# A change to a kernel

A Trainium2 kernel in raw Bass. Each change is traced through the code before it is run; then its result is given, and at the end why.

## The inputs

From the reference program:

~~~python
D_MODEL = 2048
BATCH = 1
SEQ = 512
DEPTH = 2
CHUNK = 64
EPS = 1e-6
NUM_BUCKETS = 32
MAX_DISTANCE = 1024
N_ATTN_HEADS = 16
A_HEADS = N_ATTN_HEADS
A_KV_HEADS = 4
A_HEAD_DIM = D_MODEL // 32
A_WIDTH = A_HEADS * A_HEAD_DIM
A_KV_WIDTH = A_KV_HEADS * A_HEAD_DIM
A_WINDOW = 128
B_HEADS = 4
B_QK_DIM = D_MODEL // 16
B_V_DIM = D_MODEL // 8
B_QK_WIDTH = B_HEADS * B_QK_DIM
B_V_WIDTH = B_HEADS * B_V_DIM
B_CONV = 4
C_HEADS = N_ATTN_HEADS
C_HEAD_DIM = D_MODEL // 16
C_WIDTH = C_HEADS * C_HEAD_DIM
C_LATENT = D_MODEL // 4
C_IDX_HEADS = 8
C_IDX_DIM = D_MODEL // 32
C_TOPK_MAX = 256
C_QUERY_BLOCK = 128
EVEN_WIDTHS = (A_WIDTH, A_KV_WIDTH, A_KV_WIDTH, A_WIDTH,
               B_QK_WIDTH, B_QK_WIDTH, B_V_WIDTH, B_HEADS, B_HEADS, B_V_WIDTH, B_V_WIDTH)
EVEN_IN = sum(EVEN_WIDTHS)
EVEN_OUT = A_WIDTH + B_V_WIDTH
ODD_WIDTHS = (C_WIDTH, C_LATENT, C_IDX_HEADS * C_IDX_DIM, C_IDX_DIM, C_IDX_HEADS, C_WIDTH)
ODD_IN = sum(ODD_WIDTHS)
def setup_inputs(seed: int = 0) -> dict:
    key = jax.random.key(seed)
    ks = jax.random.split(key, 24)
    ne = (DEPTH + 1) // 2
    no = DEPTH // 2
    f32 = jnp.float32
    def nrm(k, shape, scale):
        return jax.random.normal(k, shape, f32) * scale
    def gain(k, shape):
        return 1.0 + 0.02 * jax.random.normal(k, shape, f32)
    return {
        'x': nrm(ks[0], (BATCH, SEQ, D_MODEL), 1.0),
        'rel_bias': nrm(ks[1], (NUM_BUCKETS, N_ATTN_HEADS), 0.3),
        'norm_even': gain(ks[2], (ne, D_MODEL)),
        'w_in_even': nrm(ks[3], (ne, D_MODEL, EVEN_IN), D_MODEL ** -0.5),
        'a_q_norm': gain(ks[4], (ne, A_HEAD_DIM)),
        'a_k_norm': gain(ks[5], (ne, A_HEAD_DIM)),
        'a_sinks': nrm(ks[6], (ne, A_HEADS), 0.5),
        'b_conv_w': nrm(ks[7], (ne, B_CONV, 2 * B_QK_WIDTH), B_CONV ** -0.5),
        'b_conv_b': nrm(ks[8], (ne, 2 * B_QK_WIDTH), 0.02),
        'b_i_bias': nrm(ks[9], (ne, B_HEADS), 0.1),
        'b_f_bias': jnp.linspace(3.0, 6.0, B_HEADS, dtype=f32)[None, :] + nrm(ks[10], (ne, B_HEADS), 0.1),
        'b_out_norm': gain(ks[11], (ne, B_V_WIDTH)),
        'w_out_even': nrm(ks[12], (ne, EVEN_OUT, D_MODEL), EVEN_OUT ** -0.5),
        'norm_odd': gain(ks[13], (no, D_MODEL)),
        'w_in_odd': nrm(ks[14], (no, D_MODEL, ODD_IN), D_MODEL ** -0.5),
        'c_kv_norm': gain(ks[15], (no, C_LATENT)),
        'c_w_uk': nrm(ks[16], (no, C_LATENT, C_HEAD_DIM), C_LATENT ** -0.5),
        'c_w_uv': nrm(ks[17], (no, C_HEADS, C_LATENT, C_HEAD_DIM), C_LATENT ** -0.5),
        'c_q_norm': gain(ks[18], (no, C_HEAD_DIM)),
        'c_k_norm': gain(ks[19], (no, C_HEAD_DIM)),
        'w_out_odd': nrm(ks[20], (no, C_WIDTH, D_MODEL), C_WIDTH ** -0.5),
    }
def setup_inputs(seed=0):
    import zlib
    import numpy as np
    out = dict(_drawn_inputs(seed))
    spreads = {}
    factors = {'norm_even': 4.534,
     'a_q_norm': 8.0,
     'a_k_norm': 8.0,
     'a_sinks': 8.0,
     'b_conv_b': 8.0,
     'b_i_bias': 200.0,
     'b_out_norm': 7.924,
     'norm_odd': 4.739,
     'c_kv_norm': 8.0,
     'c_q_norm': 8.0,
     'c_k_norm': 8.0}
    for name, (base, spread) in spreads.items():
        noise = np.random.default_rng([zlib.crc32(name.encode()), seed]).standard_normal(out[name].shape)
        drawn = base * np.exp(spread * noise) if base else spread * noise
        out[name] = __import__('jax').numpy.asarray(drawn.astype(out[name].dtype))
    for name, factor in factors.items():
        out[name] = (out[name] * factor).astype(out[name].dtype)
    return out
~~~

## The kernel

This version passes the check below. Parts that the changes do not touch are left out, as marked.

~~~python
from contextlib import ExitStack
import numpy as np
import concourse.bass as bass
from concourse import mybir
F32 = mybir.dt.float32
F32R = mybir.dt.float32r
BF16 = mybir.dt.bfloat16
BYTES = {F32: 4, F32R: 4, BF16: 2}
ALU = mybir.AluOpType
ACT = mybir.ActivationFunctionType
AX = mybir.AxisListType.X
P = 128
D = 2048
T = 512
KT = D // P
# ... lines 16 to 21 stand in the diff
A_DIM, A_PAIRS, A_KV = 64, 8, 4
M_HEADS, M_QK, M_V = 4, 128, 256
C_HEADS, C_DIM, C_LAT, C_IH, C_ID, TOPK = 16, 128, 512, 8, 64, 128
LT = C_LAT // P
# ... lines 26 to 34 left out
U0 = Q0 + 1
O0 = U0 + 3
F0 = O0 + 2 * C_HEADS
NPANEL = F0 + KT
NCOL = 0
# ... lines 40 to 50 left out
SINKS = _cols(8 * A_PAIRS)
# ... lines 52 to 58 stand in the diff
    def __init__(self, base, j=0, per=0):
        self.n = base + per * j
        self.slot = base % 2
        self.fills = base // 2 + (per // 2) * j + 1
        self.primed = not isinstance(self.n, int) or self.n >= 2
class OwnSteps:
    def __init__(self, eng, sem):
        self.eng, self.sem, self.base, self.k = eng, sem, 0, 0
    def mark(self, ins):
        ins.then_inc(self.sem, 1)
        self.k += 1
    def settle(self):
        self.eng.wait_ge(self.sem, self.base + self.k)
    def link(self, ins):
        self.mark(ins)
        self.settle()
# ... lines 75 to 80 left out
class Unit:
# ... lines 82 to 91 stand in the diff
            pv = [(b, s + k * P, k) for b, t, h, w, _, _, s in self.blocks for k in range(t + 1)]
        self.pv = pv
# ... lines 94 to 96 left out
        self.bw = 256 if even else T
        self.inv_dim = 1.0 / (A_DIM if even else C_DIM)
EVEN, ODD = Unit(True), Unit(False)
def trunk_program(nc, panels, xT, cols_in, const_src, onehot_in, rel_in, wuk_src, outT):
    x1T = nc.dram_tensor("x1T", (KT, P, T), F32, kind="Internal").ap()
    tab_d = nc.dram_tensor("tab_d", (16, NREL), F32, kind="Internal").ap()
    toep_d = nc.dram_tensor("toep_d", (16, P, T), F32, kind="Internal").ap()
    top = [-(-nc.sbuf_base // 64) * 64]
    def fixed(name, shape, dt=F32):
        size = int(np.prod(shape[1:])) * BYTES[dt]
        t = nc.alloc_sbuf_tensor_at(name, shape, dt, offset=top[0])
        top[0] += -(-size // 32) * 32
        return t
    def zone(start):
        at = [start]
        def place(name, shape, dt=F32):
            size = int(np.prod(shape[1:])) * BYTES[dt]
            t = nc.alloc_sbuf_tensor_at(name, shape, dt, offset=at[0])
            at[0] += -(-size // 32) * 32
            assert at[0] <= nc.sbuf_usable_end, (name, at[0])
            return t
        place.at = at
        return place
    xs_at = top[0]
    xs = fixed("xs", [P, KT, T])
    hh = fixed("hh", [P, KT, T], F32R)
    hl = fixed("hl", [P, KT, T], F32R)
    raw = [fixed(f"raw{i}", [P, KT, P]) for i in range(2)]
    wh = [fixed(f"wh{i}", [P, KT, P], F32R) for i in range(2)]
# ... lines 126 to 132 stand in the diff
    epsc = fixed("epsc", [P, 1])
    rtq = fixed("rtq", [P, 8])
    rq = fixed("rq", [P, 8])
    negm = fixed("negm", [P, 8])
# ... lines 137 to 140 left out
    iwt = fixed("iwt", [P, TT, C_IH])
# ... lines 142 to 151 stand in the diff
    s_at = za.at[0]
    S_a = za("S_a", [P, 8 * 256])
    pt_at = za.at[0]
# ... lines 155 to 162 stand in the diff
    acur = za("acur", [P, TT])
    selcur = za("selcur", [4, P])
    once = za("once", [32, NREL])
    tab = za("tab", [16, NREL])
    rel_sb = za("rel_sb", [NBUCKET, 16])
# ... lines 168 to 173 stand in the diff
    ksq = [zs(f"ksq{i}", [P, T]) for i in range(2)]
    krt = zs("krt", [P, T])
    kn = zs("kn", [P, T])
# ... lines 177 to 180 left out
    cy = zm("cy", [P, T])
# ... lines 182 to 188 stand in the diff
    tho = [zm(f"tho{i}", [P, T]) for i in range(2)]
# ... lines 190 to 198 left out
    zo = zone(region)
    V = zo("V", [P, TT, C_HEADS * C_DIM])
    kk = zo("kk", [P, T])
    q_c = zo("q_c", [P, T])
    zf_c = zo("zf_c", [P, T])
    s_o = zo.at[0]
    S_c = zo("S_c", [P, 1280])
# ... lines 206 to 219 stand in the diff
    ik = zq("ik", [P, T])
# ... lines 221 to 228 left out
    latf = zx("latf", [P, LT, T])
    sc = zx("sc", [P, 1152])
    wuk = zx("wuk", [P, LT, C_DIM])
# ... lines 232 to 238 left out
    SC_AT = {1: 0, 2: 256, 3: 640}
    EOFF = [0, 512, 896, 1152]
    ident = const[:, IDENT:IDENT + P]
    block1 = const[:, BLOCK1:BLOCK1 + P]
    ones = const[:, ONES:ONES + P]
# ... lines 244 to 246 left out
    with ExitStack() as ctx:
        B = [ctx.enter_context(nc.psum_tensor(f"B{i}", [P, T], F32)) for i in range(8)]
        def sem(name):
# ... lines 250 to 258 stand in the diff
        (sq_ok, qss_mm, rtq_ok, lg_mm, bias_in, negm_ok, sk_ok, p_ok, pt_mm, pt_ok, pv_mm, os_ok, oT_mm, cat_ok,
         th_ok) = map(sem, ("sq_ok qss_mm rtq_ok lg_mm bias_in negm_ok sk_ok p_ok pt_mm pt_ok pv_mm os_ok oT_mm "
                            "cat_ok th_ok").split())
        (m_par, m_conv, m_cth, m_qk, m_bc, m_st, m_T, m_E, m_sel, m_P, m_vT, m_vA, m_gth, m_num, m_h, m_hsq, m_ss,
         m_rtk, m_cat, m_em) = map(sem, ("m_par m_conv m_cth m_qk m_bc m_st m_T m_E m_sel m_P m_vT m_vA m_gth m_num m_h "
                                   "m_hsq m_ss m_rtk m_cat m_em").split())
# ... lines 265 to 273 stand in the diff
        dve_own, act_own, pool_own = sem("dve_own"), sem("act_own"), sem("pool_own")
        def u_of(u, j):
            return j if u.even else A_PAIRS + j
# ... lines 277 to 280 left out
        def _(sp):
            def load(pn):
                if pn.primed:
# ... lines 284 to 318 stand in the diff
            pool.dma_start(toep_d, bass.AP(tab_d.tensor, P - 1, [[NREL, 16], [-1, P], [1, T]])).then_inc(toep_out, 16)
            pool.wait_ge(toep_out, 16)
# ... lines 321 to 330 stand in the diff
                for s in range(TT):
                    blk = E[:, EOFF[s]:EOFF[s] + P]
# ... lines 333 to 338 stand in the diff
            pool.wait_ge(m_cat, 2 * M_HEADS)
# ... lines 340 to 342 left out
            def even_out(i, last=False):
                for s in range(2):
# ... lines 345 to 352 left out
                    add = pool.tensor_tensor(ssum[:, :], ssum[:, :], ptmp[:, :], ALU.add)
# ... lines 354 to 356 left out
                even_out(i)
# ... lines 358 to 368 stand in the diff
            dst = sc[:, SC_AT[t]:SC_AT[t] + T]
# ... lines 370 to 378 left out
            pool.wait_ge(lo_done, U0)
            for n in range(U0, O0 + 3):
# ... lines 381 to 389 stand in the diff
            def odd_out(i, last=False):
# ... lines 391 to 402 left out
        @block.tensor
# ... lines 404 to 423 stand in the diff
                                               ident[0:rows_, 0:rows_])
                return last
            def logits(u, j):
                q, sq, k = (None, sq_a, kd) if u.even else (q_c, sq_c, kk)
# ... lines 428 to 432 left out
                last.then_inc(qss_mm, 1)
# ... lines 434 to 447 stand in the diff
                pe.wait_ge(p_ok, u_of(u, j) + 1)
                n = len(u.pv)
                for i, (b, s, _) in enumerate(u.pv):
                    last = nc.tensor.transpose(B[2 + i // 4][:, (i % 4) * P:(i % 4 + 1) * P], S[:, s:s + P], ident)
                    if i % 4 == 3 or i == n - 1:
                        last.then_inc(pt_mm, 1)
            def weighted_values(u, j):
                PT, n = PT_a if u.even else PT_c, len(u.pv)
                for i, (b, _, vt) in enumerate(u.pv):
                    if i % 4 == 0:
                        pe.wait_ge(pt_ok, pt_of(u, j) + i // 4 + 1)
                    if u.even:
                        rhs = vA[:, vt, bass.ds((j // 2) * A_DIM, A_DIM)]
                    else:
                        rhs = V[:, vt, bass.ds(j * C_DIM, C_DIM)]
                    last = mm(B[6][:, b * u.ow:(b + 1) * u.ow], PT[:, i * P:(i + 1) * P], rhs,
                              i == 0 or u.pv[i - 1][0] != b, i == n - 1 or u.pv[i + 1][0] != b)
                last.then_inc(pv_mm, 1)
            def rest_of_unit(u, j):
                return {0: lambda: transpose_weights(u, j), 6: lambda: weighted_values(u, j),
                        12: lambda: outputs(u, j)}
# ... lines 469 to 480 stand in the diff
            main_panel(Panel(0), conv=0)
            main_panel(Panel(1), between={8: sum_squares})
            main_panel(Panel(2))
# ... lines 484 to 489 stand in the diff
            transpose4(B[4], vf[0]).then_inc(vT_mm, 1)
# ... lines 491 to 497 left out
                last.then_inc(acol_mm, 1)
# ... lines 499 to 506 stand in the diff
                main_panel(Panel(base, j, 2))
# ... lines 508 to 588 left out
            pe.wait_ge(lsq_ok, LT)
            for c in range(LT):
# ... lines 591 to 596 stand in the diff
                if g == 0:
# ... lines 598 to 608 stand in the diff
                        mm(dst, lath[:, c, tok], w1[:, c, :], c == 0, False)
# ... lines 610 to 635 stand in the diff
        @block.scalar
        def _(act):
            own = OwnSteps(act, act_own)
            A = nc.scalar.activation
            def split_hi(pn):
                act.wait_ge(raw_in[pn.slot], 16 * pn.fills)
                if pn.primed:
                    act.wait_ge(mm_done, pn.n - 1)
                A(wh[pn.slot][:, :, :], raw[pn.slot][:, :, :], ACT.Copy).then_inc(hi_done, 1)
            def act_hi(k, gain=None):
                A(hh[:, k, :], xs[:, k, :], ACT.Copy, scale=col(gain + k) if gain is not None else 1.0)\
                    .then_inc(h_hi, 1)
            def after_q(u, j, first=False, lookahead=True):
# ... lines 649 to 654 left out
                if u.even:
# ... lines 656 to 662 stand in the diff
                    act.wait_ge(pt_mm, pt_of(u, j) + i + 1)
                    w = min(T, P * len(u.pv) - i * T)
                    A(PT[:, i * T:i * T + w], B[2 + i][:, 0:w], ACT.Copy).then_inc(pt_ok, 1)
            def after_z(u, j, last=False):
                base = (A0 if u.even else O0) + 1
                S, zf, th = (S_a, zf_a, th_a) if u.even else (S_c, zf_c, th_c)
                n = 8 if u.even else 4
                act.wait_ge(qss_mm, u_of(u, j) + 1)
                A(rtq[:, 0:n], B[6][:, 0:n], ACT.Sqrt, bias=epsc[:, :], scale=u.inv_dim).then_inc(rtq_ok, 1)
# ... lines 672 to 678 stand in the diff
                A(th[:, :], zf[:, :], ACT.Tanh, scale=0.5).then_inc(th_ok, 1)
                act.wait_ge(negm_ok, u_of(u, j) + 1)
# ... lines 681 to 683 left out
                if u.even:
# ... lines 685 to 702 stand in the diff
            act.wait_ge(ss_mm, 1)
            act.wait_ge(setup, 1)
# ... lines 705 to 833 left out
            act.wait_ge(lss_mm, 1)
            A(latr[:, :], B[6][:, :], ACT.Sqrt, bias=epsc[:, :], scale=1.0 / C_LAT).then_inc(lrt_ok, 1)
# ... lines 836 to 865 stand in the diff
                    split_hi(Panel(F0 + 2 + s, i, 2))
        @block.vector
        def _(dve):
            own = OwnSteps(dve, dve_own)
            V_ = nc.vector
            def split_lo(pn):
                dve.wait_ge(hi_done, pn.n + 1)
                V_.tensor_tensor(wl[pn.slot][:, :, :], raw[pn.slot][:, :, :], wh[pn.slot][:, :, :].bitcast(F32),
                                 ALU.subtract).then_inc(lo_done, 1)
            def evac(pn, out, rows_=slice(0, P), out_rows=None):
# ... lines 876 to 881 stand in the diff
                    ins = V_.tensor_tensor(hl[:, k, :], xs[:, k, :], hi, ALU.subtract)
                else:
                    ins = V_.scalar_tensor_tensor(hl[:, k, :], xs[:, k, :], col(gain + k), hi, ALU.mult, ALU.subtract)
                ins.then_inc(h_lo, 1)
# ... lines 886 to 908 left out
            def gate_out(u, j):
                dve.wait_ge(oT_mm, u_of(u, j) + 1)
                V_.scalar_tensor_tensor(xs[:, bass.ds(j, 1), :].rearrange("p a n -> p (a n)"), B[7][:, :], 0.5,
# ... lines 912 to 918 stand in the diff
                    gate_out(u, j - 1)
                    if not u.even:
# ... lines 921 to 939 stand in the diff
                    V_.tensor_tensor(sink_arg[:, :], negm[:, :], ns, ALU.subtract).then_inc(sk_ok, 1)
# ... lines 941 to 944 left out
                if not last:
# ... lines 946 to 955 stand in the diff
                                             ALU.mult, ALU.mult))
# ... lines 957 to 965 stand in the diff
                evac(Panel(p), kf[p][:, :]).then_inc(evac_done, 1)
                split_lo(Panel(2 + p))
            for p in range(2):
# ... lines 969 to 971 left out
                own.link(V_.reciprocal(kn[:, :], krt[:, :]))
# ... lines 973 to 983 stand in the diff
            dve.wait_ge(evac_done, GATES + 1)
# ... lines 985 to 1003 left out
            def head(h, first=False, last=False):
                pn = [Panel(M0 + u, h, 8) for u in range(10)]
                if first:
# ... lines 1007 to 1013 stand in the diff
                for u, dst in ((0, qs), (1, ks)):
# ... lines 1015 to 1021 left out
                    for tap in range(3):
                        ins = V_.scalar_tensor_tensor(cy[:, :], cx[:, tap:tap + T], hp[:, 4 * u + tap:4 * u + tap + 1],
# ... lines 1024 to 1040 left out
                for s, (bank, c) in enumerate([(2, 0), (3, 0), (4, 0), (3, 384)]):
                    w = T - s * P
                    e = E[:, EOFF[s]:EOFF[s] + w]
                    ins = V_.scalar_tensor_tensor(e, B[bank][:, c:c + w], 0.25 * float(M_QK) ** -0.5, e,
# ... lines 1045 to 1056 left out
                for w in range(2):
                    ins = V_.tensor_tensor(hn[w][:, :], B[2 + w][:, :], dd[:, :], ALU.mult)
# ... lines 1059 to 1127 left out
            def take(t, rounds):
                w, at = P * (t + 1), SC_AT[t]
                dst = sc[:, at:at + w]
                nonlocal bodies
                own.settle()
                with dve.Fori(bodies + 1, bodies + 1 + rounds // UNROLL) as n:
                    for r in range(UNROLL):
                        if r:
                            dve.wait_ge(*scored[t])
                            dve.wait_ge(taken8[r - 1], n)
                        V_.max(v8[:, :], dst).then_inc(found8[r], 1)
                        dve.wait_ge(*scored[t])
                        dve.wait_ge(found8[r], n)
                        V_.match_replace(dst, v8[:, :], dst, TAKEN).then_inc(taken8[r], 1)
                    dve.wait_ge(taken8[UNROLL - 1], n)
                bodies += rounds // UNROLL
# ... lines 1144 to 1149 left out
            def make_mask(t):
                w, at = P * (t + 1), SC_AT[t]
                c = ODD.blocks[t][6]
# ... lines 1153 to 1159 stand in the diff
                evac(Panel(CKV + c), latf[:, c, :]).then_inc(evac_done, 1)
# ... lines 1161 to 1171 stand in the diff
                V_.scalar_tensor_tensor(latf[:, c, :], latf[:, c, :], col(G_LAT + c), latr[:, :], ALU.mult, ALU.mult)\
                    .then_inc(lat_ok, 1)
            for c in range(LT):
                dve.wait_ge(lath_ok, c + 1)
# ... lines 1176 to 1198 stand in the diff
                after_q(ODD, j)
                after_z(ODD, j)
# ... lines 1201 to 1212 stand in the diff
                    dve.wait_ge(mm_done, pn.n + 1)
# ... lines 1214 to 1219 left out
            odd_out(0)
# ... lines 1221 to 1227 stand in the diff
    rel = np.arange(NREL) - (T - 1)
# ... lines 1229 to 1233 left out
def kernel(**inputs):
# ... lines 1235 to 1270 left out
    cols = np.zeros((P, NCOL), f32)
# ... lines 1272 to 1290 left out
    const = np.zeros((P, NCONST), f32)
    const[:, IDENT:IDENT + P] = np.eye(P)
    const[0:64, BLOCK1:BLOCK1 + 64] = 1
    const[64:128, BLOCK1 + 64:BLOCK1 + 128] = 1
# ... lines 1295 to 1302 stand in the diff
        "panels": panels,
# ... lines 1304 to 1315 left out
~~~

## The check

Each version is built for the chip and then run in the instruction-level simulator with its race detector on. The run must end, and the outputs must be finite and agree with the reference within bounds. A version can fail by a data race, a semaphore race, a deadlock, NaN or inf, wrong values, a read of memory that it has not written, or a refusal by the build. The simulator fills memory that was never written with NaN and refuses most reads of bytes that still belong to an earlier tile.

## Change 1, to the kernel above

~~~diff
--- before.py
+++ after.py
@@ -16,6 +16,8 @@
 TT = T // P
 EPS = 1e-6
 NEG = -1e30
+POOL_TILES = range(6, 14)
+LO_BEFORE = [0, KT, 2 * KT - len(POOL_TILES), 3 * KT - len(POOL_TILES)]
 UNROLL = 4
 TAKEN = -3e38
 FUTURE = -1e38
@@ -52,7 +54,7 @@
 I_BIAS = _cols(1)
 F_BIAS = _cols(1)
 M_PAR = _cols(12 * M_HEADS)
-IDENT, BLOCK1, ONES, HEAD1, SEL, NCONST = 0, 128, 256, 384, 386, 386 + 512
+IDENT, BLOCK1, ONES, HEAD1, NCONST = 0, 128, 256, 384, 386
 NREL = 640
 NBUCKET = 32
 class Panel:
@@ -82,10 +84,9 @@
     def __init__(self, even):
         self.even = even
         if even:
-            self.blocks = [(2 * t + h, t, h, 256, 2 + (2 * t + h) // 2, (h % 2) * 256, (2 * t + h) * 256)
+            self.blocks = [(2 * t + h, t, h, 256 if t else P, 2 + t, h * 256, (2 * t + h) * 256)
                            for t in range(TT) for h in range(2)]
-            pv = [(b, s + k * P, t - 1 + k) for b, t, h, w, _, _, s in self.blocks
-                  for k in range(2) if t - 1 + k >= 0]
+            pv = [(b, s + k * P, t + 1 - w // P + k) for b, t, h, w, _, _, s in self.blocks for k in range(w // P)]
         else:
             place = {0: (3, 384, 0), 1: (4, 0, 128), 2: (3, 0, 384), 3: (2, 0, 768)}
             self.blocks = [(t, t, 0, P * (t + 1), *place[t]) for t in range(TT)]
@@ -126,7 +127,6 @@
     wl = [fixed(f"wl{i}", [P, KT, P], F32R) for i in range(2)]
     const = fixed("const", [P, NCONST])
     cols = fixed("cols", [P, NCOL])
-    identb = fixed("identb", [P, P], BF16)
     rstd = fixed("rstd", [P, T])
     kgain = fixed("kgain", [P, 2])
     nsink = fixed("nsink", [P, 8 * A_PAIRS])
@@ -142,10 +142,10 @@
     v8 = fixed("v8", [P, 8])
     region = top[0]
     za = zone(region)
-    kd = za("kd", [P, A_KV, P + T])
+    kd = za("kd", [P, A_KV, T])
     qm = za("qm", [P, 2, T])
+    sq_a = za("sq_a", [P, T])
     bias_a = za("bias_a", [P, 2, 256])
-    sq_a = za("sq_a", [P, T])
     zf_a = za("zf_a", [P, T])
     th_a = za("th_a", [P, T])
     sz_a = za("sz_a", [P, T])
@@ -155,8 +155,9 @@
     PT_a = za("PT_a", [P, 4 * T])
     os_a = za("os_a", [P, T])
     vA = za("vA", [P, TT, A_KV * A_DIM])
+    za.at[0] += 2048
     keep_at = za.at[0]
-    wm = za("wm", [P, 2, 256], BF16)
+    wm = za("wm", [P, 256])
     rows = za("rows", [4, 2, T])
     acol = za("acol", [P, 16])
     hp = za("hp", [P, 12])
@@ -168,6 +169,7 @@
     zs = zone(s_at)
     ss4 = zs("ss4", [P, 4, T])
     sq4 = zs("sq4", [P, 4, T])
+    sqx = zone(region)("sqx", [P, 4, T])
     zs = zone(s_at)
     kf = [zs(f"kf{i}", [P, T]) for i in range(2)]
     vf = [zs(f"vf{i}", [P, T]) for i in range(2)]
@@ -182,7 +184,7 @@
     cth = zm("cth", [P, T])
     qs = zm("qs", [P, T])
     ks = zm("ks", [P, T])
-    early_end = region + 4 * (A_KV * (P + T) + 2 * T)
+    early_end = region + 4 * (A_KV * T + 3 * T)
     assert zm.at[0] <= early_end
     zm.at[0] = early_end
     mvf = [zm(f"mvf{i}", [P, T]) for i in range(2)]
@@ -206,14 +208,14 @@
     pt_o = zo.at[0]
     PT_c = zo("PT_c", [P, 1280])
     os_c = zo("os_c", [P, T])
-    bias_c = zo("bias_c", [P, 1, T])
-    sq_c = zo("sq_c", [P, T])
+    bias_c = zo("bias_c", [P, 1280])
+    sq_c = PT_c[:, 0:T]
     mask_c = zo("mask_c", [P, 1280], BF16)
     th_c = os_c
     zq = zone(s_o)
     kfc = zq("kfc", [P, T])
-    zq = zone(pt_o)
     ksqc = zq("ksqc", [P, T])
+    zq = zone(pt_o + 4 * T)
     krc = zq("krc", [P, T])
     zq = zone(region)
     iq = zq("iq", [P, TT, T])
@@ -250,9 +252,9 @@
             return ctx.enter_context(nc.semaphore(name))
         raw_in = [sem("raw_in0"), sem("raw_in1")]
         (hi_done, lo_done, mm_done, evac_done, h_hi, h_lo, const_in, tab_in, tab_mm, tab_sb, tab_out, toep_out,
-         x_sq, x_ss, ss_mm, ss_rt, setup, identb_ok, rstd_ok) = map(sem, (
+         x_sq, x_ss, ss_mm, ss_rt, setup, rstd_ok, cols_ok, x_sqp, h_lo2, bias_ok) = map(sem, (
              "hi_done lo_done mm_done evac_done h_hi h_lo const_in tab_in tab_mm tab_sb tab_out toep_out "
-             "x_sq x_ss ss_mm ss_rt setup identb_ok rstd_ok").split())
+             "x_sq x_ss ss_mm ss_rt setup rstd_ok cols_ok x_sqp h_lo2 bias_ok").split())
         x_in = [sem(f"x_in{i}") for i in range(4)]
         (ksq_ok, kss_mm, krt_ok, kd_ok, vT_mm, vA_ok, gate_f, gate_u, gate_a, acol_mm, acol_ok) = map(sem, (
             "ksq_ok kss_mm krt_ok kd_ok vT_mm vA_ok gate_f gate_u gate_a acol_mm acol_ok").split())
@@ -265,9 +267,9 @@
         res_in = [sem("res_in0"), sem("res_in1")]
         x1_out = sem("x1_out")
         y_out = [sem("y_out0"), sem("y_out1")]
-        (iw_mm, iw_ok, isc_mm, rl_ok, rl_used, rl_used3, lsq_ok, lss_mm, lrt_ok, lat_ok, lath_ok, latl_ok, ck_mm, ckf_ok,
+        (iw_mm, iw_ok, isc_mm, rl_ok, rl_used, rl_used3, lsq_ok, lss_mm, lrt_ok, lat_ok, lath_ok, latl_ok, ck_mm,
          cksq_ok, ckss_mm, ckrt_ok, kk_ok, mask_ok, x1_ss, wuk_in) = map(sem, (
-             "iw_mm iw_ok isc_mm rl_ok rl_used rl_used3 lsq_ok lss_mm lrt_ok lat_ok lath_ok latl_ok ck_mm ckf_ok "
+             "iw_mm iw_ok isc_mm rl_ok rl_used rl_used3 lsq_ok lss_mm lrt_ok lat_ok lath_ok latl_ok ck_mm "
              "cksq_ok ckss_mm ckrt_ok kk_ok mask_ok x1_ss wuk_in").split())
         found8 = [sem(f"found8_{r}") for r in range(UNROLL)]
         taken8 = [sem(f"taken8_{r}") for r in range(UNROLL)]
@@ -284,35 +286,31 @@
                     sp.wait_ge(lo_done, pn.n - 1)
                 sp.dma_start(raw[pn.slot][:, :, :].rearrange("p k c -> p (k c)"),
                              panels[bass.ds(pn.n, 1), :, :].rearrange("a p n -> p (a n)")).then_inc(raw_in[pn.slot], 16)
-            sp.dma_start(const[:, :], const_src).then_inc(const_in, 16)
-            sp.dma_start(cols[:, :], cols_in).then_inc(const_in, 16)
+            sp.dma_start(cols[:, :], cols_in).then_inc(cols_ok, 16)
             for c in range(4):
                 sp.dma_start(xs[:, 4 * c:4 * c + 4, :],
                              xT[4 * c:4 * c + 4, :, :].rearrange("k p n -> p k n")).then_inc(x_in[c], 16)
-                if c == 0:
-                    load(Panel(0))
-            load(Panel(1))
+                if c < 2:
+                    load(Panel(c))
+            sp.dma_start(const[:, :], const_src).then_inc(const_in, 16)
             with sp.Fori(1, NPANEL // 2) as i:
                 load(Panel(0, i, 2))
                 load(Panel(1, i, 2))
         @block.gpsimd
         def _(pool):
             own = OwnSteps(pool, pool_own)
+            pool.memset(epsc[:, :], EPS).then_inc(setup, 1)
+            for c, sq in ((0, ss4), (1, sq4)):
+                pool.wait_ge(x_in[c], 16)
+                own.mark(pool.tensor_tensor(sq[:, :, :], xs[:, 4 * c:4 * c + 4, :], xs[:, 4 * c:4 * c + 4, :],
+                                            ALU.mult))
+            own.settle()
+            pool.tensor_tensor(ss4[:, :, :], ss4[:, :, :], sq4[:, :, :], ALU.add).then_inc(x_sqp, 1)
             pool.dma_start(once[:, :], onehot_in).then_inc(tab_in, 16)
             pool.dma_start(rel_sb[:, :], rel_in).then_inc(tab_in, 16)
-            for z in range(2):
-                own.mark(pool.memset(wm[:, z, :], NEG))
-            own.settle()
-            own.mark(pool.memset(wm[0:64, 0, 128:192], 0.0))
-            own.mark(pool.memset(wm[64:128, 0, 128:256], 0.0))
-            own.mark(pool.memset(wm[0:64, 1, 64:192], 0.0))
-            own.mark(pool.memset(wm[64:128, 1, 128:256], 0.0))
-            own.settle()
-            pool.memset(epsc[:, :], EPS).then_inc(setup, 1)
-            for c in range(1, 4):
-                pool.wait_ge(x_sq, c + 1)
-                pool.tensor_tensor(ss4[:, :, :], ss4[:, :, :], sq4[:, :, :], ALU.add).then_inc(x_ss, 1)
-                pool.wait_ge(x_ss, c)
+            own.link(pool.memset(wm[:, :], NEG))
+            own.mark(pool.memset(wm[0:64, 64:192], 0.0))
+            own.link(pool.memset(wm[64:128, 128:256], 0.0))
             pool.wait_ge(tab_sb, 1)
             pool.dma_start(tab_d, tab[:, :]).then_inc(tab_out, 16)
             pool.wait_ge(tab_out, 16)
@@ -321,10 +319,16 @@
             def load_bias_a(j):
                 pool.dma_start(bias_a[:, :, :], toep_d[bass.ds(2 * j, 2), :, 256:512].rearrange("a p n -> p a n"))\
                     .then_inc(bias_in, 16)
+            def mask_bias_a(unit):
+                pool.wait_ge(bias_in, 16 * unit)
+                pool.tensor_tensor(bias_a[:, :, :], bias_a[:, :, :], wm[:, :].unsqueeze(1).to_broadcast([P, 2, 256]),
+                                   ALU.add).then_inc(bias_ok, 1)
             load_bias_a(0)
+            mask_bias_a(1)
             with pool.Fori(1, A_PAIRS) as j:
                 pool.wait_ge(negm_ok, j)
                 load_bias_a(j)
+                mask_bias_a(j + 1)
             with pool.Fori(1, M_HEADS + 1) as made:
                 pool.wait_ge(cat_ok, A_PAIRS)
                 pool.wait_ge(m_E, made)
@@ -333,6 +337,12 @@
                     last = pool.affine_select(out=blk, in_=blk, pattern=[[1, P]], compare_op=ALU.is_ge, fill=0.0,
                                               base=0, channel_multiplier=-1)
                 last.then_inc(m_sel, 1)
+            def act_lo2(phase):
+                for i, k in enumerate(POOL_TILES):
+                    pool.wait_ge(h_hi, KT * phase + k + 1)
+                    pool.tensor_tensor(hl[:, k, :], xs[:, k, :], hh[:, k, :].bitcast(F32), ALU.subtract)\
+                        .then_inc(h_lo2, 1)
+            act_lo2(1)
             def load_res(src, m, s):
                 pool.dma_start(res[s][:, :], src[bass.ds(m, 1), :, :].rearrange("a p n -> p (a n)"))\
                     .then_inc(res_in[s], 16)
@@ -358,11 +368,15 @@
             own.leave(KT // 2 - 1)
             even_out(KT // 2 - 1, last=True)
             pool.wait_ge(x1_out, 16 * KT)
-            pool.wait_ge(h_lo, 3 * KT)
+            pool.wait_ge(h_lo, LO_BEFORE[3])
             pool.dma_start(wuk[:, :, :], wuk_src).then_inc(wuk_in, 16)
             def load_bias_c(h):
-                pool.dma_start(bias_c[:, 0, :], toep_d[bass.ds(h, 1), :, :].rearrange("a p n -> p (a n)"))\
-                    .then_inc(bias_in, 16)
+                for b, t, _, w, _, _, c in ODD.blocks:
+                    pool.dma_start(bias_c[:, c:c + w], toep_d[bass.ds(h, 1), :, T - w:T].rearrange("a p n -> p (a n)"))\
+                        .then_inc(bias_in, 16)
+            def mask_bias_c(h):
+                pool.wait_ge(bias_in, 16 * A_PAIRS + 64 * h + 64)
+                pool.tensor_tensor(bias_c[:, :], bias_c[:, :], mask_c[:, :], ALU.add).then_inc(bias_ok, 1)
             load_bias_c(0)
             pool.wait_ge(iw_ok, 1)
             t = TT - 1
@@ -381,9 +395,13 @@
                 pool.wait_ge(hi_done, n + 1)
                 pool.tensor_tensor(wl[n % 2][:, :, :], raw[n % 2][:, :, :], wh[n % 2][:, :, :].bitcast(F32),
                                    ALU.subtract).then_inc(lo_done, 1)
+            pool.wait_ge(mask_ok, 1)
+            mask_bias_c(0)
             with pool.Fori(1, C_HEADS) as h:
                 pool.wait_ge(negm_ok, A_PAIRS + h)
                 load_bias_c(h)
+                mask_bias_c(h)
+            act_lo2(3)
             pool.wait_ge(pv_mm, A_PAIRS + C_HEADS)
             load_res(x1T, 0, 0)
             load_res(x1T, 1, 1)
@@ -404,20 +422,28 @@
         def _(pe):
             def mm(out, lhsT, rhs, start=True, stop=True):
                 return nc.tensor.matmul(out, lhsT, rhs, start=start, stop=stop)
-            def main_panel(pn, conv=None, between=None):
-                pe.wait_ge(lo_done, pn.n + 1)
-                if pn.primed:
-                    pe.wait_ge(evac_done, pn.n - 1)
+            def wait_tile(phase, k):
+                if phase in (1, 3) and k in POOL_TILES:
+                    pe.wait_ge(h_lo2, len(POOL_TILES) * (phase // 2) + POOL_TILES.index(k) + 1)
+                else:
+                    mine = k if phase in (0, 2) or k < POOL_TILES[0] else k - len(POOL_TILES)
+                    pe.wait_ge(h_lo, LO_BEFORE[phase] + mine + 1)
+            def main_panel(pn, conv=None, between=None, tiles=range(KT)):
+                if tiles[0] == 0:
+                    pe.wait_ge(lo_done, pn.n + 1)
+                    if pn.primed:
+                        pe.wait_ge(evac_done, pn.n - 1)
                 acc, w1, w2 = B[pn.slot], wh[pn.slot], wl[pn.slot]
-                for k in range(KT):
+                for k in tiles:
                     if between and k in between:
                         between[k]()
                     if conv is not None:
-                        pe.wait_ge(h_lo, KT * conv + k + 1)
+                        wait_tile(conv, k)
                     mm(acc[:, :], w1[:, k, :], hh[:, k, :], k == 0, False)
                     mm(acc[:, :], w1[:, k, :], hl[:, k, :], False, False)
                     last = mm(acc[:, :], w2[:, k, :], hh[:, k, :], False, k == KT - 1)
-                last.then_inc(mm_done, 1)
+                if tiles[-1] == KT - 1:
+                    last.then_inc(mm_done, 1)
             def transpose4(bank, src, rows_=P):
                 for t in range(TT):
                     last = nc.tensor.transpose(bank[:, t * P:t * P + rows_], src[:, t * P:(t + 1) * P],
@@ -434,14 +460,10 @@
                 for b, t, h, w, bank, c, _ in u.blocks:
                     dst = B[bank][:, c:c + w]
                     if u.even:
-                        mm(dst, qm[:, h, t * P:(t + 1) * P],
-                           kd[:, :, :].rearrange("p g n -> p (g n)")[:, bass.ds((j // 2) * (P + T) + t * P, w)],
-                           True, False)
-                        mask = wm[:, min(t, 1), :]
+                        last = mm(dst, qm[:, h, t * P:(t + 1) * P],
+                                  kd[:, :, :].rearrange("p g n -> p (g n)")[:, bass.ds((j // 2) * T + (t + 1) * P - w, w)])
                     else:
-                        mm(dst, q_c[:, t * P:(t + 1) * P], kk[:, 0:w], True, False)
-                        mask = mask_c[:, ODD.blocks[t][6]:ODD.blocks[t][6] + w]
-                    last = mm(dst, identb[:, :], mask, False, True)
+                        last = mm(dst, q_c[:, t * P:(t + 1) * P], kk[:, 0:w])
                 last.then_inc(lg_mm, 1)
             def transpose_weights(u, j):
                 S = S_a if u.even else S_c
@@ -469,12 +491,12 @@
             def outputs(u, j):
                 pe.wait_ge(os_ok, u_of(u, j) + 1)
                 transpose4(B[7], os_a if u.even else os_c).then_inc(oT_mm, 1)
-            pe.wait_ge(const_in, 32)
-            pe.wait_ge(tab_in, 32)
-            mm(B[2][0:16, 0:512], rel_sb[:, :], once[:, 0:512])
-            mm(B[3][0:16, 0:NREL - 512], rel_sb[:, :], once[:, 512:NREL]).then_inc(tab_mm, 1)
             def sum_squares():
-                pe.wait_ge(x_ss, 3)
+                pe.wait_ge(tab_in, 32)
+                mm(B[2][0:16, 0:512], rel_sb[:, :], once[:, 0:512])
+                mm(B[3][0:16, 0:NREL - 512], rel_sb[:, :], once[:, 512:NREL]).then_inc(tab_mm, 1)
+                pe.wait_ge(const_in, 16)
+                pe.wait_ge(x_ss, 2)
                 for k in range(4):
                     last = mm(B[7][:, :], ones, ss4[:, k, :], k == 0, k == 3)
                 last.then_inc(ss_mm, 1)
@@ -484,6 +506,8 @@
             for p in range(2):
                 if p:
                     main_panel(Panel(3))
+                if p == 0:
+                    pe.wait_ge(tab_sb, 1)
                 pe.wait_ge(ksq_ok, p + 1)
                 mm(B[2 + p][:, :], block1, ksq[p][:, :]).then_inc(kss_mm, 1)
             pe.wait_ge(evac_done, 3)
@@ -499,8 +523,6 @@
             main_panel(Panel(5))
             main_panel(Panel(6), between={8: gate_columns})
             pe.wait_ge(kd_ok, 2)
-            pe.wait_ge(setup, 1)
-            pe.wait_ge(identb_ok, 1)
             pe.wait_ge(vA_ok, 2)
             logits(EVEN, 0)
             def unit(u, base, j):
@@ -591,6 +613,11 @@
                 last = mm(B[6][:, :], ones, latsq[:, c, :], c == 0, c == LT - 1)
             last.then_inc(lss_mm, 1)
             main_panel(Panel(Q0))
+            pe.wait_ge(wuk_in, 16)
+            pe.wait_ge(lat_ok, LT)
+            for c in range(LT):
+                last = mm(B[6][:, :], wuk[:, c, :], latf[:, c, :], c == 0, c == LT - 1)
+            last.then_inc(ck_mm, 1)
             for g in range(4):
                 pn = Panel(U0 + g)
                 pe.wait_ge(lo_done, pn.n + 1)
@@ -598,11 +625,16 @@
                     pe.wait_ge(latl_ok, LT)
                     pe.wait_ge(evac_done, U0)
                     pe.wait_ge(rl_ok, 3 * C_IH)
+                if g == 1:
+                    pe.wait_ge(cksq_ok, 1)
+                    mm(B[7][:, :], ones, ksqc[:, :]).then_inc(ckss_mm, 1)
                 if g >= 2:
                     pe.wait_ge(evac_done, pn.n - 1)
                 w1 = wh[pn.slot][:, :, :].rearrange("p (c a) n -> p c (a n)", c=LT)
                 w2 = wl[pn.slot][:, :, :].rearrange("p (c a) n -> p c (a n)", c=LT)
                 for t in range(TT):
+                    if (g, t) == (1, 3):
+                        pe.wait_ge(ckrt_ok, 1)
                     dst = B[4 * (g % 2) + t][:, :]
                     tok = slice(t * P, (t + 1) * P)
                     for c in range(LT):
@@ -610,26 +642,16 @@
                         mm(dst, lath[:, c, tok], w2[:, c, :], False, False)
                         last = mm(dst, latl[:, c, tok], w1[:, c, :], False, c == LT - 1)
                 last.then_inc(mm_done, 1)
-            pe.wait_ge(wuk_in, 16)
-            pe.wait_ge(evac_done, U0 + 3)
-            for c in range(LT):
-                last = mm(B[2][:, :], wuk[:, c, :], latf[:, c, :], c == 0, c == LT - 1)
-            last.then_inc(ck_mm, 1)
-            def key_squares():
-                pe.wait_ge(cksq_ok, 1)
-                mm(B[3][:, :], ones, ksqc[:, :]).then_inc(ckss_mm, 1)
-            main_panel(Panel(O0 + 1), between={6: key_squares})
+            main_panel(Panel(O0 + 1))
             pe.wait_ge(evac_done, O0 + 1)
             pe.wait_ge(kk_ok, 1)
-            pe.wait_ge(mask_ok, 1)
             logits(ODD, 0)
             with pe.Fori(1, C_HEADS) as j:
                 unit(ODD, O0, j)
-            main_panel(Panel(F0), conv=3, between={
-                13: lambda: transpose_weights(ODD, C_HEADS - 1),
-                14: lambda: weighted_values(ODD, C_HEADS - 1),
-                15: lambda: outputs(ODD, C_HEADS - 1)})
-            main_panel(Panel(F0 + 1))
+            main_panel(Panel(F0), conv=3, tiles=range(KT - 1))
+            main_panel(Panel(F0 + 1), tiles=range(KT - 1), between=rest_of_unit(ODD, C_HEADS - 1))
+            main_panel(Panel(F0), conv=3, tiles=[KT - 1])
+            main_panel(Panel(F0 + 1), tiles=[KT - 1])
             with pe.Fori(1, KT // 2) as i:
                 main_panel(Panel(F0, i, 2))
                 main_panel(Panel(F0 + 1, i, 2))
@@ -656,7 +678,8 @@
                     A(sq_a[0:64, :], qm[0:64, 0, :], ACT.Square)
                     A(sq_a[64:128, :], qm[64:128, 1, :], ACT.Square).then_inc(sq_ok, 1)
                 else:
-                    A(sq_c[:, :], q_c[:, :], ACT.Square).then_inc(sq_ok, 1)
+                    act.wait_ge(pv_mm, u_of(u, j))
+                    A(sq_c, q_c[:, :], ACT.Square).then_inc(sq_ok, 1)
             def move_blocks(u, j):
                 PT = PT_a if u.even else PT_c
                 for i in range(u.banks):
@@ -672,7 +695,7 @@
                 if not last:
                     split_hi(Panel(base + 2, j, 2))
                 else:
-                    for k in range(KT - 1):
+                    for k in range(8):
                         act.wait_ge(cat_ok, A_PAIRS + k + 1)
                         act_hi(k)
                 act.wait_ge(evac_done, Panel(base, j, 2).n + 1)
@@ -685,18 +708,16 @@
                     act.wait_ge(sk_ok, j + 1)
                     ins = A(esink[:, :], sink_arg[:, :], ACT.Exp)
                 ins.then_inc(p_ok, 1)
-            act.wait_ge(const_in, 32)
-            A(identb[:, :], ident, ACT.Copy).then_inc(identb_ok, 1)
+            act.wait_ge(cols_ok, 16)
             for c in range(4):
                 act.wait_ge(x_in[c], 16)
                 for k in range(4 * c, 4 * c + 4):
                     act_hi(k, G_EVEN)
-                if c > 1:
-                    act.wait_ge(x_ss, c - 1)
-                A((sq4 if c else ss4)[:, :, :], xs[:, 4 * c:4 * c + 4, :], ACT.Square).then_inc(x_sq, 1)
-                if c == 0:
-                    split_hi(Panel(0))
-            split_hi(Panel(1))
+                if c < 2:
+                    split_hi(Panel(c))
+            A(sqx[:, :, :], xs[:, 8:12, :], ACT.Square).then_inc(x_sq, 1)
+            act.wait_ge(x_sqp, 1)
+            A(sq4[:, :, :], xs[:, 12:16, :], ACT.Square).then_inc(x_sq, 1)
             act.wait_ge(tab_mm, 1)
             A(tab[:, 0:512], B[2][0:16, :], ACT.Copy)
             A(tab[:, 512:NREL], B[3][0:16, 0:NREL - 512], ACT.Copy).then_inc(tab_sb, 1)
@@ -836,30 +857,35 @@
             for c in range(LT):
                 act.wait_ge(lat_ok, c + 1)
                 A(lath[:, c, :], latf[:, c, :], ACT.Copy).then_inc(lath_ok, 1)
+            act.wait_ge(ck_mm, 1)
+            A(kfc[:, :], B[6][:, :], ACT.Copy)
+            A(ksqc[:, :], B[6][:, :], ACT.Square).then_inc(cksq_ok, 1)
             ahead(Q0)
             act.wait_ge(evac_done, Q0 + 1)
-            A(sq_c[:, :], q_c[:, :], ACT.Square).then_inc(sq_ok, 1)
+            A(sq_c, q_c[:, :], ACT.Square).then_inc(sq_ok, 1)
             for g in range(4):
+                if g == 1:
+                    act.wait_ge(ckss_mm, 1)
+                    A(krc[:, :], B[7][:, :], ACT.Sqrt, bias=epsc[:, :], scale=1.0 / C_DIM).then_inc(ckrt_ok, 1)
                 ahead(U0 + g)
                 if g == 0:
                     act.wait_ge(rl_used3, C_IH)
                 for t in range(TT):
                     ins = A(V[:, t, g * T:(g + 1) * T], B[4 * (g % 2) + t][:, :], ACT.Copy)
                 ins.then_inc(evac_done, 1)
-            act.wait_ge(ckf_ok, 1)
-            A(ksqc[:, :], kfc[:, :], ACT.Square).then_inc(cksq_ok, 1)
-            act.wait_ge(ckss_mm, 1)
-            A(krc[:, :], B[3][:, :], ACT.Sqrt, bias=epsc[:, :], scale=1.0 / C_DIM).then_inc(ckrt_ok, 1)
             after_z(ODD, 0)
             with act.Fori(1, C_HEADS - 1) as j:
                 after_q(ODD, j)
                 after_z(ODD, j)
             after_q(ODD, C_HEADS - 1)
             after_z(ODD, C_HEADS - 1, last=True)
+            for k in range(8, KT - 1):
+                act.wait_ge(cat_ok, A_PAIRS + k + 1)
+                act_hi(k)
+            split_hi(Panel(F0 + 1))
             move_blocks(ODD, C_HEADS - 1)
             act.wait_ge(cat_ok, A_PAIRS + KT)
             act_hi(KT - 1)
-            split_hi(Panel(F0 + 1))
             with act.Fori(0, KT // 2 - 1) as i:
                 for s in range(2):
                     act.wait_ge(mm_done, F0 + 2 * i + s + 1)
@@ -876,6 +902,8 @@
                 dve.wait_ge(mm_done, pn.n + 1)
                 return V_.tensor_tensor(out, B[pn.slot][rows_, :], rstd[rows_, :], ALU.mult)
             def act_lo(k, phase, gain=None):
+                if phase in (1, 3) and k in POOL_TILES:
+                    return
                 dve.wait_ge(h_hi, KT * phase + k + 1)
                 hi = hh[:, k, :].bitcast(F32)
                 if gain is None:
@@ -912,7 +940,7 @@
                                         (sz_a if u.even else zf_c)[:, :], ALU.mult, ALU.mult).then_inc(cat_ok, 1)
             def after_z(u, j, first=False, last=False):
                 base = (A0 if u.even else O0) + 1
-                S, th, bias = (S_a, th_a, bias_a) if u.even else (S_c, th_c, bias_c)
+                S, th = (S_a, th_a) if u.even else (S_c, th_c)
                 zf, sz = (zf_a, sz_a) if u.even else (zf_c, zf_c)
                 n = u.nb
                 if not first:
@@ -921,19 +949,21 @@
                         dve.wait_ge(cat_ok, u_of(u, j))
                 evac(Panel(base, j, 2), zf[:, :]).then_inc(evac_done, 1)
                 if last:
-                    for k in range(6):
+                    for k in range(POOL_TILES[0]):
                         act_lo(k, 3)
                 dve.wait_ge(rtq_ok, u_of(u, j) + 1)
                 own.link(V_.reciprocal(rq[:, 0:n], rtq[:, 0:n]))
                 dve.wait_ge(lg_mm, u_of(u, j) + 1)
-                dve.wait_ge(bias_in, 16 * (u_of(u, j) + 1))
+                dve.wait_ge(bias_ok, u_of(u, j) + 1)
                 for b, t, h, w, bank, c, s in u.blocks:
                     own.mark(V_.scalar_tensor_tensor(S[:, s:s + w], B[bank][:, c:c + w], rq[:, b:b + 1],
-                                                     bias[:, h, u.bw - w:u.bw], ALU.mult, ALU.add))
+                                                     bias_a[:, h, 256 - w:256] if u.even else bias_c[:, s:s + w],
+                                                     ALU.mult, ALU.add))
                 own.settle()
                 if u.even:
-                    own.link(V_.tensor_reduce(negm[:, :], S[:, :].rearrange("p (b n) -> p b n", b=n), AX, ALU.max,
-                                              negate=True))
+                    by_block = S[:, :].rearrange("p (b n) -> p b n", b=n)
+                    own.mark(V_.tensor_reduce(negm[:, 0:2], by_block[:, 0:2, 0:P], AX, ALU.max, negate=True))
+                    own.link(V_.tensor_reduce(negm[:, 2:8], by_block[:, 2:8, :], AX, ALU.max, negate=True))
                     ns = nsink[:, bass.ds(8 * j, 8)]
                     V_.tensor_tensor(negm[:, :], negm[:, :], ns, ALU.min).then_inc(negm_ok, 1)
                     dve.wait_ge(negm_ok, j + 1)
@@ -946,10 +976,9 @@
                     split_lo(Panel(base + 2, j, 2))
                 dve.wait_ge(th_ok, u_of(u, j) + 1)
                 own.link(V_.scalar_tensor_tensor(sz[:, :], th[:, :], 1.0, zf[:, :], ALU.add, ALU.mult))
-            dve.wait_ge(const_in, 32)
+            dve.wait_ge(cols_ok, 16)
             own.mark(V_.memset(qm[0:64, 1, :], 0.0))
             own.mark(V_.memset(qm[64:128, 0, :], 0.0))
-            own.mark(V_.memset(kd[:, :, 0:P], 0.0))
             own.mark(V_.scalar_tensor_tensor(kgain[:, 0:1], col(G_AQ), float(A_DIM) ** -0.5, col(G_AK),
                                              ALU.mult, ALU.mult))
             own.mark(V_.scalar_tensor_tensor(kgain[:, 1:2], col(G_CQ), float(C_DIM) ** -0.5, col(G_CK),
@@ -957,9 +986,13 @@
             own.link(V_.tensor_scalar(nsink[:, :], col(SINKS, 8 * A_PAIRS), -1.0, None, ALU.mult))
             for k in range(KT):
                 act_lo(k, 0, G_EVEN)
-                if k == 3:
-                    split_lo(Panel(0))
-            split_lo(Panel(1))
+                if k in (3, 11):
+                    split_lo(Panel(k // 8))
+            dve.wait_ge(x_sqp, 1)
+            for c, sq in enumerate((sqx, sq4)):
+                dve.wait_ge(x_sq, c + 1)
+                V_.tensor_tensor(ss4[:, :, :], ss4[:, :, :], sq[:, :, :], ALU.add).then_inc(x_ss, 1)
+                dve.wait_ge(x_ss, c + 1)
             dve.wait_ge(ss_rt, 1)
             own.link(V_.reciprocal(rstd[:, :], krt[:, :]))
             for p in range(2):
@@ -973,11 +1006,10 @@
                 own.link(V_.scalar_tensor_tensor(kn[:, :], kf[p][:, :], kgain[:, 0:1], kn[:, :], ALU.mult, ALU.mult))
                 for a in range(2):
                     for b in range(2):
-                        last = V_.tensor_copy(kd[64 * b:64 * b + 64, 2 * p + a, P:P + T], kn[64 * a:64 * a + 64, :])
+                        last = V_.tensor_copy(kd[64 * b:64 * b + 64, 2 * p + a, :], kn[64 * a:64 * a + 64, :])
                         own.mark(last) if (a, b) != (1, 1) else last.then_inc(kd_ok, 1)
                 dve.wait_ge(kd_ok, p + 1)
             dve.wait_ge(vT_mm, 2)
-            dve.wait_ge(identb_ok, 1)
             own.mark(evac(Panel(GATES), gi[:, :], slice(0, 4)))
             evac(Panel(GATES), gf[:, :], slice(32, 36)).then_inc(evac_done, 1)
             split_lo(Panel(6))
@@ -1007,7 +1039,7 @@
                     dve.wait_ge(acol_ok, 1)
                 own.mark(V_.tensor_copy(hp[:, :], cols[:, bass.ds(M_PAR + 12 * h, 12)]))
                 own.mark(V_.tensor_copy(acur[:, :], acol[:, bass.ds(TT * h, TT)]))
-                V_.tensor_copy(selcur[:, :], const[0:4, bass.ds(SEL + P * h, P)]).then_inc(m_par, 1)
+                V_.tensor_copy(selcur[:, :], const[0:4, bass.ds(IDENT + h, 1)].to_broadcast([4, P])).then_inc(m_par, 1)
                 if first:
                     own.mark(V_.memset(cx[:, 0:3], 0.0))
                 own.settle()
@@ -1153,7 +1185,7 @@
                 return V_.tensor_scalar(mask_c[:, c:c + w], sc[:, at:at + w], TAKEN * 0.9, NEG, ALU.is_gt, ALU.mult)
             dve.wait_ge(iw_ok, 1)
             dve.wait_ge(x1_out, 16 * KT)
-            dve.wait_ge(h_lo, 3 * KT)
+            dve.wait_ge(h_lo, LO_BEFORE[3])
             add_scores(1)
             hide_future(1)
             for c in range(LT):
@@ -1161,11 +1193,11 @@
                 if c < 3:
                     split_lo(Panel(CKV + c + 2))
                 if c < 3:
-                    take(1, [4, 4, 8][c])
+                    take(1, 4)
                 if c == 0:
                     add_scores(2)
                     hide_future(2)
-            take(2, 4)
+            take(1, 4)
             dve.wait_ge(lrt_ok, 1)
             own.link(V_.reciprocal(latr[:, :], latr[:, :]))
             for c in range(LT):
@@ -1176,23 +1208,21 @@
                 V_.tensor_tensor(latl[:, c, :], latf[:, c, :], lath[:, c, :].bitcast(F32), ALU.subtract)\
                     .then_inc(latl_ok, 1)
             evac(Panel(Q0), q_c[:, :]).then_inc(evac_done, 1)
-            take(2, 12)
+            take(2, 16)
+            dve.wait_ge(ckrt_ok, 1)
+            own.link(V_.reciprocal(krc[:, :], krc[:, :]))
+            V_.scalar_tensor_tensor(kk[:, :], kfc[:, :], kgain[:, 1:2], krc[:, :], ALU.mult, ALU.mult)\
+                .then_inc(kk_ok, 1)
             hide_future(3)
             take(3, 16)
-            dve.wait_ge(ck_mm, 1)
-            V_.tensor_copy(kfc[:, :], B[2][:, :]).then_inc(ckf_ok, 1)
-            dve.wait_ge(evac_done, O0 + 1)
-            dve.wait_ge(lo_done, O0 + 3)
             own.mark(V_.memset(mask_c[:, 0:P], 0.0))
             own.settle()
             own.mark(V_.memset(mask_c[0:64, 64:128], NEG))
             for t in range(1, TT):
                 ins = make_mask(t)
                 own.mark(ins) if t < TT - 1 else ins.then_inc(mask_ok, 1)
-            dve.wait_ge(ckrt_ok, 1)
-            own.link(V_.reciprocal(krc[:, :], krc[:, :]))
-            V_.scalar_tensor_tensor(kk[:, :], kfc[:, :], kgain[:, 1:2], krc[:, :], ALU.mult, ALU.mult)\
-                .then_inc(kk_ok, 1)
+            dve.wait_ge(evac_done, O0 + 1)
+            dve.wait_ge(lo_done, O0 + 3)
             after_z(ODD, 0, first=True)
             with dve.Fori(1, C_HEADS - 1) as j:
                 own.enter(j, 1, ODD_STEPS)
@@ -1201,12 +1231,11 @@
             own.leave(C_HEADS - 2)
             after_q(ODD, C_HEADS - 1)
             after_z(ODD, C_HEADS - 1, last=True)
-            for k in range(6, KT - 1):
-                act_lo(k, 3)
+            act_lo(KT - 2, 3)
+            split_lo(Panel(F0 + 1))
             normalise(ODD, C_HEADS - 1)
             gate_out(ODD, C_HEADS - 1)
             act_lo(KT - 1, 3)
-            split_lo(Panel(F0 + 1))
             def odd_out(i, last=False):
                 for s in range(2):
                     pn = Panel(F0 + s, i, 2)
@@ -1221,7 +1250,7 @@
             with dve.Fori(1, KT // 2 - 1) as i:
                 odd_out(i)
             odd_out(KT // 2 - 1, last=True)
-EVEN_STEPS = 2 + 1 + 8 + 1 + 1
+EVEN_STEPS = 2 + 1 + 8 + 2 + 1
 ODD_STEPS = 1 + 1 + 4 + 1
 HEAD_STEPS = 2 + 2 * 3 + 2 * 2 + 4 + 1 + 2
 def buckets():
@@ -1295,8 +1324,6 @@
     const[:, ONES:ONES + P] = 1
     const[0:64, HEAD1] = 1
     const[64:128, HEAD1 + 1] = 1
-    for h in range(4):
-        const[h, SEL + P * h:SEL + P * h + P] = 1
     onehot = np.zeros((NBUCKET, NREL), f32)
     onehot[buckets()[:NREL - 1], np.arange(NREL - 1)] = 1
     arrays = {
~~~

### Trace

1. Hunks in order.
- POOL_TILES 6..13 and LO_BEFORE = [0, 16, 24, 40]; SEL leaves `const`; even blocks at t=0 narrow to w=128; `pv` is recomputed.
- identb goes. kd becomes [P,4,512], sq_a moves before bias_a, 2048 bytes are skipped after vA, wm becomes fp32 [P,256], sqx is new at `region`, early_end is rewritten.
- Semaphores cols_ok, x_sqp, h_lo2, bias_ok are new; identb_ok and ckf_ok go.
- Sync: load order. Pool: squares, mask additions to the biases, act_lo2. PE: wait_tile, split panels, no mask matmuls, an earlier key projection. ACT and DVE: matching changes, EVEN_STEPS, the rounds of `take`.

2. Constants. DVE does phase 0 in full (16), phase 1 without eight tiles (24), phase 2 in full (40), phase 3 eight tiles (48). `wait_tile(1, 14)` waits h_lo >= 16+6+1 = 23, the seventh DVE tile of phase 1. `wait_tile(3, 15)` waits 40+7+1 = 48. Pool tile 6 in phase 3 waits h_lo2 >= 8+0+1 = 9. All match. The waits of `3 * KT` became LO_BEFORE[3] = 40.

3. Even blocks. At t=0, w=128, `pv` gives (b, s, 0); at t=3, tiles 2 and 3. That is 14 entries, as before. Key offset `(t+1)*P - w`: 0 at t=0, 0 at t=1, 256 at t=3, inside 512. Mask columns 128:256 at t=0 give rows 0-63 columns 128:192 and rows 64-127 columns 128:256, which is old wm[0]. For t>=1 it equals old wm[1]. S[:, s+128:s+256] is unwritten for blocks 0 and 1; the max reads `by_block[:, 0:2, 0:P]`. The exponential's block lines are left out; the unit tables carry w for them.

4. Own counts. The even body gains one mark from the split reduction, and EVEN_STEPS gains one (14). ODD_STEPS has no new mark.

5. Layout in bytes from `region`. Now kd 0-8192, qm to 12288, sq_a to 14336, bias_a to 16384, zf_a to 18432, th_a to 20480, sz_a to 22528. early_end = 4*(2048+1536) = 14336, unchanged (old 4*(2560+1024)). vA moves down 2048 and the pad restores keep_at. Do tho (18432-22528) hit sz_a, which gate_out of unit 7 reads? The old tho lay on zf_a and th_a. The lines writing tho are left out; they belong to a head's output gate, while the sz_a read belongs to the last unit. No printed conflict follows.

6. Start. Pool writes ss4 from x_in[0] and sq4 from x_in[1], settles, adds, raises x_sqp. ACT writes sqx, waits x_sqp, rewrites sq4. DVE waits x_sqp and x_sq 1, adds and raises x_ss to 1, waits on it, waits x_sq 2, adds. PE waits x_ss 2. sqx occupies 0-8192 exactly; the kd memset is gone, qm starts at 8192, and kd is filled by DVE after its reading of sqx. krt overlaps sq4, but ACT writes it after ss_mm, which follows x_ss 2.

7. const. `const_in` is 16 now, waited by PE in sum_squares before `ones`. DVE reads `const` for selcur without a wait of its own; it has passed ss_rt, which follows ss_mm and so const_in. Column IDENT+h over rows 0-3 is 1 only in row h, the same selector. cols have cols_ok on ACT and DVE.

8. Banks 2 and 3 hold the table product inside panel 1. Could the key squares overwrite them before ACT copies? `pe.wait_ge(tab_sb, 1)` closes it. PE waits tab_in, which Pool starts after its squares; neither Pool nor ACT waits on PE there.

9. Even bias. Load j waits negm_ok j, after DVE read the old bias. The mask addition waits bias_in 16(j+1); DVE waits bias_ok j+1. For j=7: 128 and 8. The second memsets on wm overwrite part of what the first one wrote; `own.link` waits between. Both inputs are SBUF.

10. Pool low halves. act_lo2(1) follows the four-head loop and precedes load_res. It waits h_hi 16+k+1, raised by ACT after its hh write. The WAR on hl follows ACT's own wait before replacing hh, whose phase 1 lines are left out. In phase 3 ACT writes hh only after `qss_mm` of unit 15, issued behind the z panel; the TensorE page says matmuls complete in program order, so hl is free too.

11. Odd keys. PE runs Q0, waits wuk_in and lat_ok 4, writes B6. latr was read from B6 before lrt_ok, hence before lat_ok. ACT copies and squares B6 into kfc and ksqc, then cksq_ok. At g=1 PE waits cksq_ok before using B7 and B6; g=1, t=3 would overwrite B7, and ckrt_ok is waited there. ACT raises ckrt_ok before ahead(U0+1) and its evacuation, so no cycle. Panel U0+1 needs Pool's lo splits, which depend on the scores, not on DVE's wait for ckrt_ok as printed.

12. Memory of that move. kfc is s_o to +2048 and ksqc +2048 to +4096, inside S_c's 5120. sq_c takes pt_o to +2048, krc the next 2048. Are lath, latl or rl there while live? Their placements are left out. kk is written after ckrt_ok, and ACT passed rl_used3 at g=0 before that, so a relu buffer under kk is finished. The early writes at s_o and pt_o stay an open risk.

13. sq_c against PT_c in the loop. ACT waits pv_mm >= 8+j before squaring, i.e. unit j-1's values are done. Does it deadlock? Those values need move_blocks(j-1). It is in neither printed part of after_z, and `move_blocks(ODD, C_HEADS - 1)` stands alone at the end, so it belongs to the left-out start of after_q. The z panel j was split in after_z(j-1), and PE reaches tile 6 without sq_ok. The next PT write waits pt_mm, behind the read of sq_c.

14. Odd bias. Each head has four DMAs: widths 128, 256, 384, 512 sum to 1280. Pool waits 128+64h+64, the full total: 192 at h=0, 1152 at h=15. bias_ok becomes 9+h, DVE's u_of+1. mask_ok precedes the first addition; the Fori reload waits negm_ok 8+h. bias_c with sq_c removed grows 1024 bytes while const drops 2048 and identb 256.

15. Top-k. Rounds for t=1: 4+4+4+4 = 16; t=2: 16; t=3: 16. All multiples of UNROLL. DVE waits evac_done O0+1 before evacuating O0+1, so counts do not mix.

16. Ending. PE does F0 tiles 0-14, then F0+1 tiles 0-14 with the last unit at 0, 6, 12, then both tiles 15. F0+1 needs ACT's split, placed before move_blocks, and DVE's, before normalise. ACT's tiles 8-14 wait cat_ok up to 23, given by gate_out(14) in DVE's last after_z. DVE handles 0-5, 14, 15; Pool 6-13. The two open groups are in different banks, each with start only at k=0. mm_done rises F0, then F0+1.

17. Weighing. Every printed count and order closes. The riskiest new access is sq_c on PT_c, closed by `act.wait_ge(pv_mm, u_of(u, j))`. What remains is the unseen placement of the latent halves under early kfc and sq_c, and of head buffers over shifted sz_a. The forecast is a pass.

Verdict before the run: it passes the check (chance of passing: 75 in 100).

### Result

The version passed the check.

## Why change 1 passed

A near version deadlocked:

~~~text
DeadlockException: Deadlock detected!
simulate(): machine quiescent with 7 timeline(s) still parked — deadlock:
  The program has branches, so an instruction said to be still to come may never run.
  Core 0: ACT is stuck at I-3683 (Activation, kernel.py:725): setup (Sem118) is 0 and must be >= 1. Nothing found on this core adds to it.
  Core 0: PL is stuck at I-5774 (FusedRegOps, just before kernel.py:319): negm_ok (Sem144) is 0 and must be >= 1. DVE I-4613 (TensorTensor, kernel.py:967) would add 1, but comes 53 instructions after I-4527, where DVE is stuck; 4 more instructions would add to it.
[cut]
~~~

From that version to this one:

~~~diff
--- before.py
+++ after.py
@@ -300,4 +300,5 @@
         def _(pool):
             own = OwnSteps(pool, pool_own)
+            pool.memset(epsc[:, :], EPS).then_inc(setup, 1)
             for c, sq in ((0, ss4), (1, sq4)):
                 pool.wait_ge(x_in[c], 16)
~~~

The easiest thing to lose was the single increment of `setup`. The change deletes `pool.memset(epsc[:, :], EPS).then_inc(setup, 1)` from its place after the `wm` memsets and puts the same line at the head of the Pool block. It also drops the tensor block's `pe.wait_ge(setup, 1)`. The scalar block keeps `act.wait_ge(setup, 1)`, after `act.wait_ge(ss_mm, 1)` and ahead of the first square root that takes `epsc` as bias.

The near version differs only in lacking the new line. Its message says that ACT waits for `setup` (Sem118) to be >= 1, that it is 0, and "Nothing found on this core adds to it". Pool is stuck too: `negm_ok` is 0 where it needs 1, after the first bias load and mask, and the DVE instruction that would add 1 lies 53 past I-4527, where DVE is stuck. The printed part of the message does not name DVE's wait. Likely it is `dve.wait_ge(ss_rt, 1)`, which needs ACT's square root.

The rule comes from the code and the message: a wait needs an increment that some engine executes. With the line first in Pool's stream it depends on nothing. It also writes `epsc`, so the bias is never unwritten memory.

On a chip. No chip run of this version is shown, and a pass in the simulator leaves that open.

The trace in hindsight. The forecast was right, but no step followed `setup` or `epsc`. Step 1 lists Pool's squares, mask additions and `act_lo2` and omits the moved memset. Step 6 covers the start without ACT's `setup` wait. Step 17's "Every printed count and order closes" therefore claims more than the trace had checked: `setup` was not counted, though it does close. Recounted, it gets one increment, and the one wait left, on ACT, needs 1. Steps 6 and 7 gave most support to the start, steps 11 and 14 to the odd layer. Steps 5, 10, 12 and 13 rested partly on left-out lines: the `tho` writes, the phase 1 waits, the latent placements and the place of `move_blocks`. The pass settles those doubts for the simulator only.

To carry over. When a change moves initialisation to another place in an engine's stream and drops one of its waits, list every wait left on its semaphore and find the one line that still increments it, ahead of anything that depends on those waits.
